# A change to a kernel

A Trainium2 kernel in Tile. Each change is traced through the code before it is run; then its result is given, and at the end why.

## The inputs

From the reference program:

~~~python
D_MODEL = 2048
BATCH = 1
SEQ = 128
DEPTH = 2
DEC_BATCH = 1
DEC_SEQ = 128
PAST_LEN = 128
GRID_W = 64
CHUNK = 128
QBLOCK = 128
A_WIDTH = 1024
A_GROUPS = 8
A_GDIM = A_WIDTH // A_GROUPS
NA_HEADS = 16
NA_HEAD_DIM = 64
NA_WIDTH = NA_HEADS * NA_HEAD_DIM
NA_KH_MAX = 8
NA_KW = 16
D_FF = 4 * D_MODEL
ROPE_THETA = 10000.0
EPS = 1e-6
N_MOD = 6
IN_COLS = 2 * A_WIDTH + 3 * NA_WIDTH + 2 * D_MODEL
SPLITS = [int(s) for s in np.cumsum([A_WIDTH, A_WIDTH, NA_WIDTH, NA_WIDTH, NA_WIDTH, D_MODEL])]
kernel_name = 'hybrid_gmlp_natten_prefix_diffusion_step'
_first_inputs = setup_inputs
_narrow_inputs = setup_inputs
~~~

The reference program's inputs, by name, type and shape:

~~~text
x_prompt: float32 [1, 128, 2048]
x_sample: float32 [1, 128, 2048]
cache_ctx_k: float32 [1, 2, 16, 128, 64]
cache_ctx_v: float32 [1, 2, 16, 128, 64]
c: float32 [1, 2048]
c_ctx: float32 [2048]
w_mod: float32 [2, 2048, 12288]
b_mod: float32 [2, 12288]
g_pre_mix: float32 [2, 2048]
g_post_mix: float32 [2, 2048]
g_pre_ffn: float32 [2, 2048]
g_post_ffn: float32 [2, 2048]
w_in: float32 [2, 2048, 9216]
sgu_ln_g: float32 [2, 1024]
sgu_ln_b: float32 [2, 1024]
sgu_w: float32 [2, 8, 128, 128]
sgu_b: float32 [2, 8, 128]
na_rpb: float32 [2, 16, 15, 31]
w_pa: float32 [2, 1024, 2048]
w_pb: float32 [2, 1024, 2048]
w_out: float32 [2, 2048, 2048]
w_ff1: float32 [2, 2048, 8192]
w_ff2: float32 [2, 8192, 2048]
~~~

## The kernel

This version passes the check below. Parts that the changes do not touch are left out, as marked.

~~~python
import numpy as np
import concourse.bass as bass
import concourse.tile as tile
from concourse import mybir
from concourse.masks import make_identity
F32 = mybir.dt.float32
BF16 = mybir.dt.bfloat16
F32R = mybir.dt.float32r
U8 = mybir.dt.uint8
AF = mybir.ActivationFunctionType
OP = mybir.AluOpType
AX = mybir.AxisListType
D = 2048
T = 256
DEPTH = 2
EPS = 1e-6
NEG = -3.0e38
# ... lines 18 to 24 stand in the diff
MOD_QUADS = []
for _l in range(DEPTH):
    for _ms in ((1, 0), (2,), (4, 3), (5,)):
        MOD_QUADS += [(_l, _m, _q) for _q in range(4) for _m in _ms]
BG_LIMIT = 5.0
# ... lines 30 to 56 stand in the diff
        self.after = 0
class Group:
    __slots__ = ("n", "tok", "rhs", "post", "ps", "part", "acc")
    def __init__(self, n, rhs, post, tok=False):
        self.n, self.rhs, self.post, self.tok = n, rhs, post, tok
        self.ps = self.acc = None
        self.part = False
def _metered(load, key, fn, fixed, per_k):
    def call(out, *a, **k):
        n = 1
        for d in out.shape[1:]:
            n *= d
        load[key] += fixed + per_k * n / 1000.0
        return fn(out, *a, **k)
    return call
class _Meter:
    def __init__(self, load, eng):
        self.load, self.eng = load, eng
    def __getattr__(self, name):
        fast = name in ("tensor_scalar", "tensor_copy")
        return _metered(self.load, "dve", getattr(self.eng, name), 0.08, 0.55 if fast else 1.05)
def body(tc, io):
# ... lines 79 to 99 stand in the diff
        return tinyp.tile([128, 16], F32, tag="tiny", name="tiny")[:, :n]
    def aux():
        return psa.tile([128, 512], F32, tag="aux", name="aux")
    def v4(t, n=4):
        return t.rearrange("p (b t) -> p b t", b=n)
    def f(t):
        return t.bitcast(F32)
    load = dict(dve=0.0, act=0.0)
    act = _metered(load, "act", nc.scalar.activation, 0.2, 0.83)
    dve = _Meter(load, nc.vector)
    tt = dve.tensor_tensor
    X = {}
    def load_x(src):
        for c in range(4):
            X[c] = v4(u4())
            nc.sync.dma_start(X[c], src[:, 4 * c:4 * c + 4, :])
# ... lines 116 to 126 left out
    sbc = cst.tile([128, 2, D], F32, name="sbc")
    c2 = sbc[:, 0, :32]
    nc.sync.dma_start(c2, io["c2"].rearrange("g (p f) -> (g p) f", f=32))
    act(c2, c2, AF.Silu)
    ident = cst.tile([128, 128], F32, name="ident")
    make_identity(nc, ident)
    ones = cst.tile([128, 128], F32, name="ones")
    dve.memset(ones, 1.0)
    epsb = cst.tile([128, 1], F32, name="epsb")
    dve.memset(epsb, EPS)
    neg = cst.tile([128, 1], F32, name="neg")
    dve.memset(neg, NEG)
# ... lines 139 to 144 stand in the diff
        return mv[:, l, m, kt, g:g + 1]
    def derive(l, m, k0, nk):
        ready.update((l, m, k) for k in range(k0, k0 + nk))
        d = mv[:, l, m, k0:k0 + nk, :]
        if m in (1, 4):
            g = gv[:, l, 0 if m == 1 else 2, k0:k0 + nk]
            dve.scalar_tensor_tensor(d, d, 1.0, g[:, :, None].to_broadcast([128, nk, 2]), op0=OP.add, op1=OP.mult)
        elif m in (2, 5):
            g = gv[:, l, 1 if m == 2 else 3, k0:k0 + nk]
            tt(d, d, g[:, :, None].to_broadcast([128, nk, 2]), op=OP.mult)
    def mod_dot(job):
        l, m, q, k = job.mod
        if k == 0:
            modacc[l, m] = tiny(16).rearrange("p (k h g) -> p k h g", k=4, h=2)
        part = modacc[l, m]
        for g in range(2):
            dve.scalar_tensor_tensor(job.raw if g else junk, job.raw, 1.0,
                                     sbc[:, g, 1024 * (k % 2):1024 * (k % 2) + 1024], op0=OP.mult, op1=OP.mult,
                                     accum_out=part[:, k // 2, k % 2, g:g + 1])
# ... lines 164 to 169 left out
    bg, bgm = [], []
    def pump(queue):
        if queue:
            try:
                next(queue[0])
            except StopIteration:
                queue.pop(0)
    def drain(queue):
        while queue:
            pump(queue)
# ... lines 180 to 182 left out
        for _ in range(FIN_LAG):
# ... lines 184 to 192 left out
        tt(d, d, bm, op=OP.add)
        derive(l, m, k0, nb)
    def mod_mm(job):
# ... lines 196 to 200 left out
        r = v4(job.raw, nk)
# ... lines 202 to 204 left out
                             start=kt < 4, stop=kt > 11, skip_group_check=True, tile_position=(0, 32 * c))
        if k0 + nk == 16:
            bgm.append(mod_fin(l, m, 4 * q + (2 * (k // 4) if job.fine else 0), nb, p))
    def mod_jobs(n):
        l, m, q = MOD_QUADS[n]
        return [Job(io["wm"][8 * n + k], mod=(l, m, q, k), fine=n < 2) for k in range(8)]
    def pair():
        return u4(F32R).rearrange("p (k h t) -> p k h t", k=2, h=2)
# ... lines 213 to 224 stand in the diff
    def spread(r):
        o = aux()
# ... lines 227 to 238 stand in the diff
        if first:
            tt(acc, s[:, 0, :], s[:, 1, :], op=OP.add)
        else:
            tt(s[:, 0, :], s[:, 0, :], s[:, 1, :], op=OP.add)
            tt(acc, acc, s[:, 0, :], op=OP.add)
    def h_part(todo, tiles, r2, l, ma, mb, c, steps, flush):
        def finish():
            t, hl, s, u = todo.pop(0)
            tt(hl[:, u, 1, :], t[:, s, :], f(hl[:, u, 0, :]), op=OP.subtract)
        t, hls = tiles
        for b0, n in steps:
            s = slice(b0, b0 + n)
            if r2 is not None:
                tt(t[:, s, :], X[c][:, s, :], r2[:, None, :T].to_broadcast([128, n, T]), op=OP.mult)
            for b in range(b0, b0 + n):
                for g in range(2):
                    w = t[:, b, 128 * g:128 * g + 128]
                    sc, sh = mat(l, ma, 4 * c + b, g), mat(l, mb, 4 * c + b, g)
                    if g == 0 or n == 1:
                        dve.tensor_scalar(w, w, sc, sh, op0=OP.mult, op1=OP.add)
                    else:
                        act(w, w, AF.Identity, scale=sc, bias=sh)
            hl, u = hls[b0 // 2], slice(b0 % 2, b0 % 2 + n)
            act(hl[:, u, 0, :], t[:, s, :], AF.Copy)
            todo.append((t, hl, s, u))
            if len(todo) > 1:
# ... lines 265 to 286 stand in the diff
        wh, wl = job.parts
        n = (2 if job.kh < 2 else 4) if G.part else 2 * G.n
        for j in range(2):
            kt = 2 * job.kh + j
# ... lines 291 to 297 stand in the diff
                    nc.tensor.matmul(o, hh, wl[:, j, :], start=False, stop=False)
                    nc.tensor.matmul(o, lo, wh[:, j, :], start=False, stop=last)
            else:
                hh, lo = hl[:, 0, :], hl[:, 1, :]
                for b in range(4):
                    o = G.ps[:, T * b:T * b + T]
                    s = slice(128 * b, 128 * b + 128)
                    kw = dict(skip_group_check=True)
                    nc.tensor.matmul(o, wh[:, j, s], hh, start=first and b % 2 == 0, stop=False, **kw)
                    nc.tensor.matmul(o, wh[:, j, s], lo, start=False, stop=False, **kw)
                    nc.tensor.matmul(o, wl[:, j, s], hh, start=False, stop=last, **kw)
    def gtiles(src, G):
        return [Job(src[k], G, k) for k in range(G.n)]
    def mixing(l, hs):
        S = {}
        st = S.setdefault
        pre, seq = [], []
        def open_layer():
            S["wsT"] = u4()
            nc.sync.dma_start(S["wsT"], io["wsT"][l])
            for n in ("lng", "lnb", "bs"):
                t = u4()
# ... lines 320 to 329 stand in the diff
            def post(ps):
                t = u4()
                act(t, ps, AF.Gelu_apprx_tanh)
                st("u", []).append(t)
                if a == 0:
                    open_layer()
                else:
                    bg.append(sgu())
            return post
# ... lines 339 to 385 left out
        def rope(ap):
            sh = v4(s2())
# ... lines 388 to 392 left out
        def post_q(a):
            def post(ps):
                t = u4()
                act(t, ps, AF.Copy, scale=0.125)
                st("q", []).append(v4(t))
                bg.append(rope(v4(t)[:, :, 128:]))
            return post
        def post_k(a):
            def post(ps):
                p = v4(ps)
                if a == 0:
                    S["kp"] = u4()
                t = v4(u4())
                nc.sync.dma_start(t[:, :, 128:], io["ckT"][l][:, 4 * a:4 * a + 4, :])
                act(t[:, :, :128], p[:, :, 128:], AF.Copy)
                act(v4(S["kp"], 8)[:, 4 * a:4 * a + 4, :], p[:, :, :128], AF.Copy)
                st("kx", []).append(t)
                bg.append(rope(t[:, :, :128]))
                if a == 1:
# ... lines 412 to 418 stand in the diff
                    S["cv"] = u4()
                    nc.sync.dma_start(S["cv"], io["cv"][l])
                for g in range(2):
                    act(S["v"][g][:, 512 * a:512 * a + 512], ps[:, 512 * g:512 * g + 512], AF.Copy)
                if a == 1:
                    nc.sync.dma_start(io["state_v"][l], S["v"][0])
                    bg.append(attention())
            return post
        def load_bias(t):
            b = s2()
            nc.sync.dma_start(b, io["bias"][l, t])
            S["bias", t] = b
        def attention():
            yb = [pair() for _ in range(4)]
            for t in range(4):
                a, b0 = t // 2, (2 * t) % 4
                sc = [aux(), aux()]
                q, kx = S["q"][a], S["kx"][a]
                for b in range(2):
                    for s in range(2):
                        rows = slice(64 * s, 64 * s + 64)
# ... lines 440 to 487 left out
            for t in range(2):
                sc = [aux(), aux()]
                kp = v4(S["kp"], 8)
                for b in range(4):
                    for s in range(2):
                        rows = slice(64 * s, 64 * s + 64)
# ... lines 494 to 502 left out
                for s in range(2):
                    for b in range(4):
                        i = 4 * s + b
                        act(p8[:, i, :], sc[s][:, 128 * b:128 * b + 128], AF.Exp, bias=mx[:, i:i + 1], scale=1.0,
                            accum_out=sm[:, i:i + 1])
# ... lines 508 to 528 left out
                for e in range(2):
                    act(yb[2 * t + e][:, :, 0, :128], v4(o)[:, 2 * e:2 * e + 2, :], AF.Copy)
                yield
                for e in range(2):
                    y = yb[2 * t + e]
                    tt(y[:, :, 1, :128], v4(o)[:, 2 * e:2 * e + 2, :], f(y[:, :, 0, :128]), op=OP.subtract)
            for n in ("q", "kx", "kp", "v", "cv"):
                del S[n]
            S["ybv"] += yb
        m, mg = {}, []
        def until(key):
            def go():
                while not S[key]:
# ... lines 542 to 560 stand in the diff
            return post
        def merge(t, ma):
            tt(t, t, ma, op=OP.add)
            yield
            yield
            for e in range(2):
                o = aux()
                for b in range(2):
                    for g in range(2):
                        c = 512 * g + 256 * e + 128 * b
                        nc.tensor.transpose(o[:, T * b + 128 * g:T * b + 128 * g + 128], t[:, c:c + 128], ident)
                hl = pair()
                act(hl[:, :, 0, :], v4(o, 2), AF.Copy, scale=0.5)
                yield
                yield
                dve.scalar_tensor_tensor(hl[:, :, 1, :], v4(o, 2), 0.5, f(hl[:, :, 0, :]), op0=OP.mult, op1=OP.subtract)
                mg.append(hl)
        def merged(n):
            def go():
# ... lines 580 to 591 stand in the diff
        fi = lambda n, post: gtiles(wi[l, n], Group(8, hs, post))
        for a in range(2):
            seq.append(gi(2 + a, post_av(a)))
        for a in range(2):
            seq.append(fi(a, post_au(a)))
        for a in range(2):
            seq.append(fi(4 + a, post_q(a)))
        for a in range(2):
            seq.append(fi(6 + a, post_k(a)))
        for a in range(2):
            seq.append(gi(8 + a, post_v(a)))
        for j in range(4):
            seq.append(gi(10 + j, post_gate("sg")))
            if j == 0:
                seq.append(until("yav"))
            seq.append(gtiles(io["pa"][l, j], Group(4, S["yav"], post_pa(j), True)))
        for j in range(4):
            seq.append(gi(14 + j, post_gate("sg")))
            if j == 0:
# ... lines 611 to 655 stand in the diff
                act(t, ps, AF.Relu)
                act(t, t, AF.Square)
                for h in range(2):
# ... lines 659 to 741 stand in the diff
        r = []
        for k in range(modi[0], modi[0] + n):
            r += [(j, MOD_ON_PE[k]) for j in mod_jobs(k)]
        modi[0] += n
        mods.extend(r)
        mloads.extend(j for j, _ in r)
        return r
    def lay(seq):
        for s in seq:
            if not isinstance(s, list):
# ... lines 752 to 759 stand in the diff
            pace(halves, k)
        return go
    def pace(halves, k):
        P["t0"], P["m0"] = P["t"], P["md"]
        P["ml"] = MOD_LIMIT[k]
        P["rate"] = (P["end"] - P["md"]) / (halves * PACE[k])
    def need(n):
        def go():
            while P["md"] < 8 * n:
                advance()
# ... lines 770 to 780 stand in the diff
        nc.sync.dma_start(ropec, io["rope"])
        start["m"] = u4()[:, :128]
        nc.sync.dma_start(start["m"], io["cmask"])
        nc.sync.dma_start(sd.rearrange("g (p f) -> (g p) f", f=32), c2)
    def start_mask():
        dve.tensor_copy(cmask, start["m"])
    start = {}
    def start_norm():
        acc = s2()[:, :T]
        for c in range(4):
            sq = u4()
# ... lines 792 to 802 left out
    def start_h(c, steps=((0, 1), (1, 1), (2, 2))):
        def go():
            drain(bgm)
            if steps[0][0] == 0:
                start["t"] = X[c], [pair(), pair()]
                hs[0].extend(start["t"][1])
            if P["cap"] == 0:
                P["cap"] = 1
                advance()
            h_part([], start["t"], None, 0, 1, 0, c, steps, True)
            P["cap"] = SPLIT_BUFS if c == 3 else START_SPLIT
# ... lines 814 to 817 left out
    def spread_s(force=False):
        while P["s"] and (force or P["t"] >= P["s0"]):
            g, k = P["s"].pop(0)
            nc.sync.dma_start(sbc[:, g, k], sd[g:g + 1, k].to_broadcast([128, 1024]))
            P["s0"] += S_STEP
    seqs = [mixing(0, hs[0]), ffn(0, hs[1]), mixing(1, hs[2]), ffn(1, hs[3])]
    lead = seqs[0][0][:LEAD]
    for gt in lead:
        gt[0].group.part = True
    def more(i, n, nxt):
        items.append(n)
        mloads.extend(j for j, _ in nxt[:n])
# ... lines 830 to 836 stand in the diff
    mloads[:] = [j for j, _ in nxt[:8]]
    nxt = nxt[8:]
    load_x(io["xT"])
    items += [4, start_norm, lambda: drain(bgm), 4, start_h(0, ((0, 1), (1, 1))), lambda: scale_x(1, 2, 3)]
    for i, gt in enumerate(lead):
        if i == LEAD - 1:
            items.append(start_h(0, ((2, 2),)))
        lead_job(gt[0])
        more(i, FINE_MODS[i], nxt)
    for q in range(4):
        for i, gt in enumerate(lead):
            if i == LEAD - 1 and q < 3:
                items.append(start_h(q + 1))
            for j in gt[2 * q:2 * q + 2] if q else gt[1:2]:
                lead_job(j)
            if i == 4 and q < 2:
                items.append(start_mask if q else start_rest)
            if q < 3:
                if i == 0:
                    nxt = take_quads(2)
# ... lines 857 to 917 stand in the diff
            if P["ns"] < P["nl"] and P["sp"] < P["cap"]:
                split(loads[P["ns"]])
                P["ns"] += 1
                P["sp"] += 1
                P["live"] -= 1
                moved = True
            if not moved:
                return
    def one_mod():
        j, on_pe = mods[P["md"]]
        if not on_pe:
# ... lines 929 to 955 stand in the diff
                    if load["dve"] < P["ml"]:
                        one_mod()
# ... lines 958 to 978 stand in the diff
def _tiles(w):
    n, g = w.shape[-2] // 256, w.shape[-1] // 512
    w = w.reshape(w.shape[:-2] + (n, 2, 128, g, 512))
    w = np.moveaxis(w, -2, -5)
    w = np.swapaxes(w, -3, -2)
    return np.ascontiguousarray(w).reshape(w.shape[:-2] + (1024,))
def _layout(I):
    f32 = np.float32
# ... lines 987 to 992 stand in the diff
    A["bmod"] = I["b_mod"].reshape(L, 6, 16, 128).transpose(3, 0, 1, 2)
    A["gv"] = np.stack([I["g_pre_mix"], I["g_post_mix"], I["g_pre_ffn"], I["g_post_ffn"]], axis=1).reshape(
        L, 4, 16, 128).transpose(3, 0, 1, 2)
    A["wi"] = _tiles(I["w_in"])
    A["pa"] = _tiles(I["w_pa"])
    A["pb"] = _tiles(I["w_pb"])
    A["wo"] = _tiles(I["w_out"])
    A["f1"] = _tiles(I["w_ff1"])
    A["f2"] = _tiles(I["w_ff2"])
    pe = _tiles(I["w_mod"]).reshape(L, 6, 4, 8, 128, 1024)
    fine = I["w_mod"][0][:, :2 * D].reshape(4, 4, 128, 2, 8, 256)[:, :, :, :, :2]
    fine = fine.transpose(3, 4, 0, 2, 1, 5).reshape(2, 8, 128, 1024)
# ... lines 1005 to 1017 left out
    cols = np.arange(64)
    cidx = np.clip(cols[None, :] - cols[:, None] + 15, 0, 30)
    rows = np.arange(2)
    ridx = rows[None, :] - rows[:, None] + 7
    bias = I["na_rpb"][:, :, ridx[:, None, :, None], cidx[None, :, None, :]]
    bias = bias.reshape(L, 4, 2, 2, 128, 128).transpose(0, 1, 4, 3, 2, 5)
# ... lines 1024 to 1026 left out
    A["cmask"] = np.tile(~ok, (2, 2)).astype(f32)
# ... lines 1028 to 1036 left out
        rope[p, 1] = np.sin(ang.astype(np.float64)) * (-1.0 if d % 32 < 16 else 1.0)
    A["rope"] = rope
    return {k: np.ascontiguousarray(v) for k, v in A.items()}
def kernel(**inputs):
    import concourse.bacc as bacc
    from concourse.bass_utils import run_bass_kernel_spmd
    arrays = _layout({k: np.asarray(v) for k, v in inputs.items()})
    nc = bacc.Bacc("TRN2", target_bir_lowering=False, num_devices=1)
# ... lines 1045 to 1056 stand in the diff
            np.ascontiguousarray(sk), np.ascontiguousarray(sv))
~~~

## The check

Each version is built for the chip and then run in the instruction-level simulator with its race detector on. The run must end, and the outputs must be finite and agree with the reference within bounds. A version can fail by a data race, a semaphore race, a deadlock, NaN or inf, wrong values, a read of memory that it has not written, or a refusal by the build. The simulator fills memory that was never written with NaN and refuses most reads of bytes that still belong to an earlier tile. Tile gives a tile its slot at its first write; tiles of one tag take their slots in the order in which the code first writes them, while other ready work may be reordered; a deadlock over slots is found when the kernel is built. The race detector takes semaphore waits and drains, with what follows from them, as order. Queue order serves between TensorE's matmuls and transposes, except in the row-tile case below; on another engine it does not order a compute instruction's write after an earlier compute instruction's read, whatever the distance. It also counts as data races, when nothing orders them, two engines on one PSUM bank and 32-partition quadrant, reads included; two matmuls from different row tiles of one tiling mode into one bank and quadrant; and two Pool instructions in which different Q7 cores both read or both write the same 16 partitions, the cores being counted from each operand's start partition. A wait on an engine's compute instruction covers its earlier compute instructions. Most reads of SBUF or PSUM bytes last written under another tensor's name are refused, padding included.

## Change 1, to the kernel above

~~~diff
--- before.py
+++ after.py
@@ -18,7 +18,8 @@
 RAW_BUFS = 6
 MOD_BUFS = 4
 SPLIT_BUFS = 4
-U4_BUFS = 25
+HELD = 8
+BUFS = 42
 S2_BUFS = 5
 LEAD = 7
 START_MODS = [2, 2, 2, 2, 4, 4, 0]
@@ -30,27 +31,20 @@
 MOD_LIMIT = [2.0, 2.0, 2.0, 2.0]
 START_SPLIT = 3
 FINE_MODS = [0, 4, 4, 0, 0, 0, 0]
-ENDS = [18, 30, 42, 48]
-PE_QUADS = set(range(11)) | {18, 19, 30, 31, 42, 43}
+ENDS = [20, 34, 44, 48]
+PE_QUADS = set(range(11)) | {18, 19}
 FIN_LAG = 4
 MOD_AGE = 4
 START_BUFS = 6
 PACE = [0.6, 0.92, 0.92, 0.92]
 S_START = 60
 S_STEP = 4
-X_STEPS = [[(0, 4)], [(0, 4)], [(0, 4)], [(0, 2), (2, 4)]]
-HOLD = 1
-H_STEPS = [3, 0, 0, 1]
-H_FLUSH = (2, 3)
-H_DRAIN = (2, 3)
-X_BUFS = 6
-X_LEAD = 16
-FILLS = [2, 2, 4, 2, 0, 0, 2, 2, 2]
 MOD_ON_PE = [n in PE_QUADS for n in range(48)]
 LAST = [11, 4, 11, 4]
+CHAIN_AT = (0, 1, 3, 4, 5, 6, 7, 8, 9, 10, 11, 12)
 SWAP16 = [i ^ 16 for i in range(32)]
 class Job:
-    __slots__ = ("src", "raw", "group", "kh", "parts", "mod", "fine", "after", "extra")
+    __slots__ = ("src", "raw", "group", "kh", "parts", "mod", "fine", "after")
     def __init__(self, src, group=None, kh=0, mod=None, fine=False):
         self.src, self.group, self.kh, self.mod, self.fine = src, group, kh, mod, fine
         self.raw = self.parts = None
@@ -79,21 +73,18 @@
     nc = tc.nc
     pools = [
         tc.tile_pool(name="const", bufs=1),
-        tc.tile_pool(name="raw", bufs=RAW_BUFS),
-        tc.tile_pool(name="mraw", bufs=MOD_BUFS),
-        tc.tile_pool(name="spl", bufs=SPLIT_BUFS),
-        tc.tile_pool(name="u4", bufs=U4_BUFS),
+        tc.tile_pool(name="u4", bufs=BUFS),
         tc.tile_pool(name="s2", bufs=S2_BUFS),
-        tc.tile_pool(name="tiny", bufs=12),
+        tc.tile_pool(name="tiny", bufs=16),
         tc.tile_pool(name="psm", bufs=2, space=bass.MemoryType.PSUM),
         tc.tile_pool(name="psa", bufs=4, space=bass.MemoryType.PSUM),
         tc.tile_pool(name="psd", bufs=1, space=bass.MemoryType.DRAM),
     ]
-    cst, rawp, mrawp, splp, u4p, s2p, tinyp, psm, psa, psd = [p.__enter__() for p in pools]
+    cst, u4p, s2p, tinyp, psm, psa, psd = [p.__enter__() for p in pools]
     ms = tc.manual_schedule()
     ms.__enter__()
-    def u4(dt=F32):
-        return u4p.tile([128, 1024], dt, tag="u4", name="u4")
+    def u4(dt=F32, name="u4"):
+        return u4p.tile([128, 1024], dt, tag="u4", name=name)
     def s2(dt=F32):
         return s2p.tile([128, 512], dt, tag="s2", name="s2")
     def tiny(n):
@@ -139,6 +130,8 @@
     sd = psd.tile([2, D], F32, name="sd")
     mv = cst.tile([128, DEPTH, 6, 16, 2], F32, name="mv")
     junk = cst.tile([128, 1024], BF16, name="junk")
+    dump = cst.tile([128, 512], BF16, name="dump")
+    gd = psd.tile([DEPTH, 2, 2, D], F32, name="gd")
     ready = set()
     def mat(l, m, kt, g):
         assert (l, m, kt) in ready
@@ -213,12 +206,8 @@
     def hi_lo(t, hl):
         act(hl[:, :, 0, :], t, AF.Copy)
         tt(hl[:, :, 1, :], t, f(hl[:, :, 0, :]), op=OP.subtract)
-    def ones_sum(o, t, first, last):
-        n = t.shape[1]
-        for b in range(n):
-            nc.tensor.matmul(o[:, :T], ones, t[:, b, :], start=first and b == 0, stop=last and b == n - 1)
     def rms_cols(src):
-        r = tiny(2)
+        r = tiny(src.shape[1])
         act(r, src, AF.Sqrt, bias=epsb, scale=1.0 / D)
         dve.reciprocal(r, r)
         return r
@@ -227,12 +216,6 @@
         for g in range(2):
             nc.tensor.transpose(o[:, 128 * g:128 * g + 128], r[:, g:g + 1].to_broadcast([128, 128]), ident)
         return o
-    def rms_diag(o):
-        d = tiny(2)
-        for g in range(2):
-            dve.scalar_tensor_tensor(junk[:, :128], o[:, 128 * g:128 * g + 128], 1.0, ident, op0=OP.mult, op1=OP.mult,
-                                     accum_out=d[:, g:g + 1])
-        return rms_cols(d)
     def fold(acc, sq, first):
         s = v4(sq)
         tt(s[:, 0:2, :], s[:, 0:2, :], s[:, 2:4, :], op=OP.add)
@@ -265,22 +248,13 @@
                 finish()
         while flush and todo:
             finish()
-    def h_steps(hs, r2, l, ma, mb):
-        todo = []
-        for c in range(4):
-            t, hls = v4(u4()), [pair(), pair()]
-            hs.extend(hls)
-            h_part(todo, (t, hls), r2, l, ma, mb, c, ((0, 1), (1, 1), (2, 2)) if c == 0 else ((0, 2), (2, 2)),
-                   c in H_FLUSH)
-            yield
     def split(job):
-        wh = splp.tile([128, 2, 512], F32R, tag="wh", name="wh")
-        wl = splp.tile([128, 2, 512], F32R, tag="wl", name="wl")
+        wh, wl = v4(u4(F32R, "wh"), 2), v4(u4(F32R, "wl"), 2)
         r = v4(job.raw, 2)
         act(wh, r, AF.Copy)
         tt(wl, r, f(wh), op=OP.subtract)
         job.parts = (wh, wl)
-    def mm_half(job):
+    def mm_half(job, gs=(0, 1)):
         G = job.group
         if G.ps is None:
             G.ps = psm.tile([128, 1024], F32, tag="mm", name="mm")
@@ -291,7 +265,7 @@
             hl = G.rhs[kt // 2][:, kt % 2]
             first, last = kt % n == 0, kt % n == n - 1
             if G.tok:
-                for g in range(2):
+                for g in gs:
                     o = G.ps[:, 512 * g:512 * g + 512]
                     hh, lo = (hl[:, h, 128 * g:128 * g + 128] for h in range(2))
                     nc.tensor.matmul(o, hh, wh[:, j, :], start=first, stop=False)
@@ -320,10 +294,10 @@
                 nc.sync.dma_start(t, io[n][l:l + 1, :].to_broadcast([128, 1024]))
                 S[n] = t
         def post_av(a):
-            def post(ps):
-                if a == 0:
+            def post(ps, gs):
+                if a == 0 and gs[0] == 0:
                     S["av"] = [u4(), u4()]
-                for g in range(2):
+                for g in gs:
                     act(S["av"][g][:, 512 * a:512 * a + 512], ps[:, 512 * g:512 * g + 512], AF.Gelu_apprx_tanh)
             return post
         def post_au(a):
@@ -412,7 +386,7 @@
                     nc.sync.dma_start(io["state_k"][l], S["kp"])
             return post
         def post_v(a):
-            def post(ps):
+            def post(ps, gs):
                 if a == 0:
                     S["v"] = [u4(), u4()]
                     load_bias(0)
@@ -542,19 +516,19 @@
                     pump(bg)
             return go
         def post_gate(key):
-            def post(ps):
+            def post(ps, gs):
                 t = u4()
                 act(t, ps, AF.Tanh, scale=0.5)
                 S[key] = t
             return post
         def post_pa(j):
-            def post(ps):
+            def post(ps, gs):
                 t = S.pop("sg")
                 dve.scalar_tensor_tensor(t, t, 1.0, ps, op0=OP.add, op1=OP.mult)
                 m[j] = t
             return post
         def post_pb(j):
-            def post(ps):
+            def post(ps, gs):
                 t = S.pop("sg")
                 dve.scalar_tensor_tensor(t, t, 1.0, ps, op0=OP.add, op1=OP.mult)
                 bg.append(merge(t, m.pop(j)))
@@ -580,12 +554,13 @@
                 while len(mg) < n:
                     pump(bg)
             return go
-        Y = {"y": [], "acc": None}
+        Y = new_out(l, 2)
         def post_out(o):
-            def post(ps):
+            def post(ps, gs):
                 if o == 0:
-                    load_x(io["xT"] if l == 0 else xd)
-                out_stats(Y, ps, o, l, 2)
+                    load_rows(io["x"] if l == 0 else xd)
+                for g in gs:
+                    out_stats(Y, ps[:, 512 * g:512 * g + 512], o, g)
             return post
         wi = io["wi"]
         gi = lambda n, post: gtiles(wi[l, n], Group(8, hs, post, True))
@@ -611,45 +586,43 @@
                 seq.append(until("ybv"))
             seq.append(gtiles(io["pb"][l, j], Group(4, S["ybv"], post_pb(j), True)))
         for o in range(4):
-            jobs = gtiles(io["wo"][l, o], Group(8, mg, post_out(o)))
+            jobs = gtiles(io["wo"][l, o], Group(8, mg, post_out(o), True))
             if o == 0:
                 for k in range(4):
                     seq += [merged(2 * k + 2), jobs[2 * k:2 * k + 2]]
             else:
                 seq.append(jobs)
         return seq, Y
-    def out_stats(Y, src, o, l, m, plus=None):
-        if o == 0:
-            Y["acc"] = s2()[:, :T]
-            act(tiny(1), epsb, AF.Sqrt)
-        sq = u4()
-        if o < 3:
-            if plus is not None:
-                tt(src, src, plus, op=OP.add)
-            act(sq, src, AF.Square)
-            fold(Y["acc"], sq, o == 0)
-        else:
-            ends = [slice(0, 512), slice(512, 1024)]
-            if plus is not None:
-                for e in ends:
-                    tt(src[:, e], src[:, e], plus[:, e], op=OP.add)
-            for e in ends:
-                act(sq[:, e], src[:, e], AF.Square)
-            for e in range(2):
-                s = v4(sq)[:, 2 * e:2 * e + 2, :]
-                tt(s[:, 0, :], s[:, 0, :], s[:, 1, :], op=OP.add)
-                tt(Y["acc"], Y["acc"], s[:, 0, :], op=OP.add)
-        if len(Y["y"]) <= o:
-            Y["y"].append(u4())
-        y = v4(Y["y"][o])
-        s = v4(src)
-        for b in range(4):
-            for g in range(2):
-                w = slice(128 * g, 128 * g + 128)
-                act(y[:, b, w], s[:, b, w], AF.Copy, scale=mat(l, m, 4 * o + b, g))
+    def new_out(l, m):
+        return {"l": l, "m": m, "st": [tiny(4) for _ in range(2)]}
+    def load_rows(src):
+        for o in range(4):
+            X[o] = v4(u4(), 2)
+            nc.sync.dma_start(X[o], src[:, o])
+    def load_gate(Y):
+        def go():
+            l, m = Y["l"], Y["m"]
+            o = aux()
+            nc.tensor.transpose(o[:32, :128], mv[:, l, m].rearrange("p k g -> p (k g)"), ident)
+            t = s2()[:32, :128]
+            act(t, o[:32, :128], AF.Copy)
+            d = gd[l, m // 3]
+            nc.sync.dma_start(d.rearrange("g (k p) -> k g p", p=128), t)
+            Y["y"] = []
+            for k in range(4):
+                y = v4(u4(), 2)
+                Y["y"].append(y)
+                for g in range(2):
+                    nc.sync.dma_start(y[:, g, :], d[g:g + 1, 512 * k:512 * k + 512].to_broadcast([128, 512]))
+        return go
+    def out_stats(Y, src, o, g):
+        act(dump, src, AF.Square, accum_out=Y["st"][g][:, o:o + 1])
+        y = Y["y"][o][:, g, :]
+        tt(y, src, y, op=OP.mult)
     def ffn(l, hs):
         seq = []
-        Y = {"y": [], "acc": None}
+        Y = new_out(l, 5)
+        acc = []
         def post_ff1(hid):
             def post(ps):
                 t = u4()
@@ -659,83 +632,101 @@
                     hid.append(pair())
                     hi_lo(v4(t)[:, 2 * h:2 * h + 2, :], hid[-1])
             return post
+        def post_ff1_rows(hid):
+            def turn(t, g):
+                yield
+                o = aux()
+                for b in range(4):
+                    nc.tensor.transpose(o[:, 128 * b:128 * b + 128], t[:, 128 * b:128 * b + 128], ident)
+                w = slice(128 * g, 128 * g + 128)
+                for e in range(2):
+                    act(hid[e][:, :, 0, w], v4(o)[:, 2 * e:2 * e + 2, :], AF.Copy)
+                yield
+                for e in range(2):
+                    tt(hid[e][:, :, 1, w], v4(o)[:, 2 * e:2 * e + 2, :], f(hid[e][:, :, 0, w]), op=OP.subtract)
+            def post(ps, gs):
+                for g in gs:
+                    if g == 0:
+                        hid.extend([pair(), pair()])
+                    t = s2()
+                    act(t, ps[:, 512 * g:512 * g + 512], AF.Relu)
+                    act(t, t, AF.Square)
+                    bg.append(turn(t, g))
+            return post
         def post_ff2(c, o):
-            def post(ps):
+            def post(ps, gs):
                 if c == 0:
-                    t = u4()
-                    act(t, ps, AF.Copy)
-                    Y["y"].append(t)
+                    acc.append(u4())
+                    act(acc[o], ps, AF.Copy)
                 elif c < 3:
-                    t = Y["y"][o]
-                    tt(t, t, ps, op=OP.add)
+                    tt(acc[o], acc[o], ps, op=OP.add)
                 else:
-                    out_stats(Y, Y["y"][o], o, l, 5, ps)
+                    for g in gs:
+                        w = slice(512 * g, 512 * g + 512)
+                        tt(acc[o][:, w], acc[o][:, w], ps[:, w], op=OP.add)
+                        out_stats(Y, acc[o][:, w], o, g)
             return post
         for c in range(4):
             hid = []
             for o in range(4):
-                seq.append(gtiles(io["f1"][l, 4 * c + o], Group(8, hs, post_ff1(hid))))
+                rows = c == o == 0
+                seq.append(gtiles(io["f1"][l, 4 * c + o],
+                                  Group(8, hs, (post_ff1_rows if rows else post_ff1)(hid), rows)))
             for o in range(4):
-                seq.append(gtiles(io["f2"][l, o, 8 * c:8 * c + 8], Group(8, hid, post_ff2(c, o))))
+                seq.append(gtiles(io["f2"][l, o, 8 * c:8 * c + 8], Group(8, hid, post_ff2(c, o), True)))
         return seq, Y
-    def boundary(Y, hs, nxt, spill=None):
-        B = {}
-        def fill(k):
-            for _ in range(FILLS[k] if nxt and k < len(FILLS) else 0):
-                advance()
-                one_mod()
-                if P["md"] % 8 == 0:
-                    next(bgm[-1], None)
-        def s1():
-            fill(0)
-            o = aux()
-            for g in range(2):
-                nc.tensor.matmul(o[:, 2 * g:2 * g + 2], Y["acc"][:, 128 * g:128 * g + 128], ones[:, 0:2],
-                                 start=True, stop=True)
-            fill(1)
-            B["r"] = spread(rms_cols(o[:, 0:4:2]))
-            fill(2)
-        def s2_():
-            o = B["r"]
-            for c in range(4):
-                y = v4(Y["y"][c])
-                xc = X[c]
-                sq = v4(u4()) if nxt else None
-                for b0, b1 in X_STEPS[c]:
-                    b = slice(b0, b1)
-                    tt(y[:, b, :], y[:, b, :], o[:, None, :T].to_broadcast([128, b1 - b0, T]), op=OP.mult)
-                    tt(xc[:, b, :], xc[:, b, :], y[:, b, :], op=OP.add)
-                    if nxt is None:
-                        nc.sync.dma_start(io["yT"][:, 4 * c + b0:4 * c + b1, :], xc[:, b, :])
-                        continue
-                    act(sq[:, b, :], xc[:, b, :], AF.Square)
-                    if c == b0 == 0:
-                        B["o"] = aux()
-                    ones_sum(B["o"], sq[:, b, :], c == b0 == 0, c == 3 and b1 == 4)
-                if spill is not None:
-                    nc.sync.dma_start(spill[:, 4 * c:4 * c + 4, :], xc)
-                if nxt is not None:
-                    fill(3 + c)
-        def s3():
-            cols = rms_diag(B["o"])
-            fill(7)
-            r2 = spread(cols)
-            fill(8)
-            B["h"] = h_steps(hs, r2, *nxt)
-            steps(H_STEPS[0])()
-            P["hold"] = False
-        def steps(n):
-            def go():
-                for _ in range(n):
-                    if B.setdefault("n", 0) in H_DRAIN:
-                        drain(bgm)
-                    B["n"] += 1
-                    next(B["h"])
-                fill(8 + B["n"])
-            return go
+    def chain(Y, hs, nxt, spill, g):
+        def rms(st):
+            s = tiny(1)
+            dve.tensor_reduce(s, st, axis=AX.X, op=OP.add)
+            return rms_cols(s)
+        r = rms(Y["st"][g])
+        yield
+        st = tiny(4)
+        for o in range(4):
+            x = X[o][:, g, :]
+            dve.scalar_tensor_tensor(x, Y["y"][o][:, g, :], r, x, op0=OP.mult, op1=OP.add)
+            if nxt is None:
+                nc.sync.dma_start(io["y"][:, o, g], x)
+                continue
+            act(dump, x, AF.Square, accum_out=st[:, o:o + 1])
+            if spill is not None:
+                nc.sync.dma_start(spill[:, o, g], x)
         if nxt is None:
-            return [s1, s2_]
-        return [s1, s2_, s3], steps
+            return
+        yield
+        r2 = rms(st)
+        yield
+        ln, ma, mb = nxt
+        w = slice(128 * g, 128 * g + 128)
+        def low(o, t):
+            for e in range(2):
+                hl = hs[2 * o + e]
+                tt(hl[:, :, 1, w], t[:, 2 * e:2 * e + 2, :], f(hl[:, :, 0, w]), op=OP.subtract)
+        t = None
+        for o in range(4):
+            xr = s2()
+            dve.tensor_scalar(xr, X[o][:, g, :], r2, None, op0=OP.mult)
+            if t is not None:
+                low(o - 1, t)
+            yield
+            if g == 0:
+                hs.extend([pair(), pair()])
+            ps = aux()
+            for b in range(4):
+                nc.tensor.transpose(ps[:, 128 * b:128 * b + 128], xr[:, 128 * b:128 * b + 128], ident)
+            t = v4(s2())
+            for b in range(4):
+                sc, sh = mat(ln, ma, 4 * o + b, g), mat(ln, mb, 4 * o + b, g)
+                src = v4(ps)[:, b, :]
+                if b % 2 == 0:
+                    dve.tensor_scalar(t[:, b, :], src, sc, sh, op0=OP.mult, op1=OP.add)
+                else:
+                    act(t[:, b, :], src, AF.Identity, scale=sc, bias=sh)
+            for e in range(2):
+                act(hs[2 * o + e][:, :, 0, w], t[:, 2 * e:2 * e + 2, :], AF.Copy)
+            yield
+        low(3, t)
     modi = [0]
     items, loads, mloads, mods = [], [], [], []
     def take_quads(n):
@@ -752,8 +743,15 @@
                 items.append(s)
                 continue
             for j in s:
-                items.append(j)
+                items.append((j, (0, 1), True))
                 loads.append(j)
+    def lay_halves(jobs, nows=None):
+        for g in range(2):
+            for k, j in enumerate(jobs):
+                if nows is not None:
+                    items.append(nows(8 * g + k))
+                items.append((j, (g,), g == 1))
+        loads.extend(jobs)
     def to_end(n, halves, k):
         def go():
             P["end"] = 8 * n
@@ -770,11 +768,17 @@
                 one_mod()
             drain(bgm)
         return go
-    def hold():
-        P["hold"] = True
-    def extra(n):
+    def cap(n):
         def go():
-            P["xb"] = n
+            P["cap"] = n
+        return go
+    chains = [[], []]
+    def step(g, n, *args):
+        def go():
+            if n == 0:
+                chains[g].append(chain(*args, g))
+            if n in CHAIN_AT and chains[g]:
+                pump(chains[g])
         return go
     hs = [[] for _ in range(2 * DEPTH)]
     def start_rest():
@@ -830,7 +834,7 @@
         del nxt[:n]
     def lead_job(j):
         j.after = len(mloads)
-        items.append(j)
+        items.append((j, (0, 1), True))
         loads.append(j)
     first = take_quads(2)
     mods[:] = nxt = [first[8 * m + 4 * c + k] for c in range(2) for m in range(2) for k in range(4)]
@@ -857,61 +861,47 @@
                     del mloads[-16:]
                 more(i, START_MODS[i], nxt)
     items.append(load_s)
-    xd = psd.tile([128, 16, T], F32, name="xd")
+    xd = psd.tile([128, 4, 2, 512], F32, name="xd")
     take_quads(len(MOD_QUADS) - 8)
     lay(seqs[0][0][LEAD:-LAST[0]])
-    items.append(need(12))
-    lay(seqs[0][0][-LAST[0]:])
-    items.insert(len(items) - HOLD, hold)
-    items.insert(len(items) - X_LEAD, extra(X_BUFS))
     for i in range(1, 5):
-        Y = seqs[i - 1][1]
+        seq, Y = seqs[i - 1]
+        items += [need((12, 24, 36, 48)[i - 1]), load_gate(Y)]
+        lay(seq[-LAST[i - 1]:-1])
+        items.insert(len(items) - 8, cap(HELD))
+        items.append(need(ENDS[i - 1]))
+        args = (Y, hs[i], (i // 2, 1, 0) if i % 2 == 0 else (i // 2, 4, 3), xd if i == 2 else None) if i < 4 else (
+            Y, None, None, None)
+        first = (lambda a: lambda p: (lambda: step(0, p - 8, *a)()))(args)
+        lay_halves(seq[-1], first)
         if i == 4:
-            items += boundary(Y, None, None)
+            items += [step(1, p, *args) for p in range(2)]
             break
-        nxt = (i // 2, 1, 0) if i % 2 == 0 else (i // 2, 4, 3)
-        items.append(need(ENDS[i - 1]))
-        chain, steps = boundary(Y, hs[i], nxt, xd if i == 2 else None)
-        items += chain
-        items.append(extra(0))
-        items.append(to_end(ENDS[i], 8 * (26 if i == 2 else 32), i))
-        first = seqs[i][0][0]
-        for j, n in zip(first, H_STEPS[1:]):
-            lay([[j]])
-            items.append(steps(n))
-        lay([first[len(H_STEPS) - 1:]])
+        def second(p, a=args):
+            def go():
+                step(0, p + 8, *a)()
+                step(1, p, *a)()
+            return go
+        lay_halves(seqs[i][0][0], second)
+        items.append(cap(SPLIT_BUFS))
+        items.append(to_end(ENDS[i], 8 * (24 if i == 2 else 30), i))
         lay(seqs[i][0][1:-LAST[i]])
-        items.append(need((0, 24, 36, 48)[i]))
-        lay(seqs[i][0][-LAST[i]:])
-        if i < 3:
-            items.insert(len(items) - HOLD, hold)
-            items.insert(len(items) - X_LEAD, extra(X_BUFS))
-    P = dict(nl=0, nm=0, ns=0, live=0, mlive=0, xlive=0, sp=0, cap=0, md=0, t=0, free=False, hold=False, xb=0, ml=0.0, t0=0, m0=0, rate=0.0, s0=S_START,
+    P = dict(nl=0, nm=0, ns=0, live=0, mlive=0, sp=0, cap=0, md=0, t=0, free=False, ml=0.0, t0=0, m0=0, rate=0.0, s0=S_START,
              s=[(g, slice(k, k + 1024)) for g in range(2) for k in (0, 1024)], end=8 * ENDS[0])
-    def fetch(j, pool, tag):
-        j.raw = pool.tile([128, 1024], F32, tag=tag, name=tag)
+    def fetch(j, name):
+        j.raw = u4(name=name)
         j.after = P["t"]
         nc.sync.dma_start(j.raw, j.src)
     def advance():
         while True:
             moved = False
-            if P["nm"] < len(mloads) and (P["mlive"] < MOD_BUFS or P["xlive"] < (START_BUFS if P["nm"] < 64 else P["xb"])):
-                j = mloads[P["nm"]]
-                j.extra = P["mlive"] >= MOD_BUFS
-                if j.extra:
-                    fetch(j, u4p, "u4")
-                    P["xlive"] += 1
-                else:
-                    fetch(j, mrawp, "mraw")
-                    P["mlive"] += 1
+            if P["nm"] < len(mloads) and P["mlive"] < MOD_BUFS + (START_BUFS if P["nm"] < 64 else 0):
+                fetch(mloads[P["nm"]], "mraw")
+                P["mlive"] += 1
                 P["nm"] += 1
                 moved = True
-            if P["hold"]:
-                if moved:
-                    continue
-                return
             if P["nl"] < len(loads) and P["live"] < RAW_BUFS and loads[P["nl"]].after <= P["nm"]:
-                fetch(loads[P["nl"]], rawp, "raw")
+                fetch(loads[P["nl"]], "raw")
                 P["nl"] += 1
                 P["live"] += 1
                 moved = True
@@ -929,27 +919,30 @@
             spread_s(True)
         (mod_mm if on_pe else mod_dot)(j)
         P["md"] += 1
-        P["xlive" if j.extra else "mlive"] -= 1
+        P["mlive"] -= 1
     def quota():
         return P["m0"] + P["rate"] * (P["t"] - P["t0"])
-    def ease():
+    def ease(n):
         for k in load:
-            load[k] = max(0.0, load[k] - 2.62)
+            load[k] = max(0.0, load[k] - 2.62 * n)
     for it in items:
-        advance()
         if callable(it):
+            if not P["free"]:
+                advance()
             it()
         elif isinstance(it, int):
             for _ in range(it):
                 advance()
                 one_mod()
         else:
+            advance()
+            job, gs, last = it
             pump(bgm)
             if max(load.values()) < BG_LIMIT:
                 pump(bg)
-            mm_half(it)
-            P["sp"] -= 1
-            P["t"] += 1
+            mm_half(job, gs)
+            P["sp"] -= last
+            P["t"] += len(gs) / 2 if job.group.tok else 1
             spread_s()
             if P["free"] and P["md"] < min(P["nm"], P["end"], quota()) and P["t"] - mods[P["md"]][0].after >= MOD_AGE:
                 if not mods[P["md"]][1]:
@@ -958,21 +951,22 @@
                 elif P["md"] + 1 < P["nm"] and P["t"] - mods[P["md"] + 1][0].after >= MOD_AGE:
                     one_mod()
                     one_mod()
-            ease()
-            G = it.group
-            if G.part and it.kh in (0, 1, 3, 5, 7):
-                if it.kh == 0:
+            ease(len(gs) / 2)
+            G = job.group
+            if G.part and job.kh in (0, 1, 3, 5, 7):
+                if job.kh == 0:
                     G.acc = u4()
                     act(G.acc, G.ps, AF.Copy)
                 else:
                     tt(G.acc, G.acc, G.ps, op=OP.add)
                 G.ps = None
-                if it.kh == 7:
-                    G.post(G.acc)
+                if job.kh == 7:
+                    G.post(*((G.acc, gs) if G.tok else (G.acc,)))
                     G.acc = None
-            elif it.kh == G.n - 1:
-                G.post(G.ps)
-                G.ps = None
+            elif job.kh == G.n - 1:
+                G.post(*((G.ps, gs) if G.tok else (G.ps,)))
+                if last:
+                    G.ps = None
     ms.__exit__(None, None, None)
     for p in reversed(pools):
         p.__exit__(None, None, None)
@@ -987,6 +981,7 @@
     L = DEPTH
     A = {}
     xx = np.concatenate([I["x_prompt"][0], I["x_sample"][0]], axis=0)
+    A["x"] = xx.reshape(2, 128, 4, 512).transpose(1, 2, 0, 3)
     A["xT"] = xx.T.reshape(16, 128, T).transpose(1, 0, 2)
     cc = np.stack([I["c_ctx"], I["c"][0]], axis=-1)
     A["cT"] = cc.reshape(16, 128, 2).transpose(1, 0, 2)
@@ -1045,12 +1040,12 @@
     io = {}
     for n, a in arrays.items():
         io[n] = nc.dram_tensor(n, a.shape, mybir.dt.from_np(a.dtype), kind="ExternalInput").ap()
-    for n, s in (("yT", (128, 16, T)), ("state_k", (DEPTH, 128, 1024)), ("state_v", (DEPTH, 128, 1024))):
+    for n, s in (("y", (128, 4, 2, 512)), ("state_k", (DEPTH, 128, 1024)), ("state_v", (DEPTH, 128, 1024))):
         io[n] = nc.dram_tensor(n, s, F32, kind="ExternalOutput").ap()
     with tile.TileContext(nc) as tc:
         body(tc, io)
     r = run_bass_kernel_spmd(nc, [arrays], core_ids=[0]).results[0]
-    y = r["yT"].transpose(2, 1, 0).reshape(T, D)
+    y = r["y"].transpose(2, 0, 1, 3).reshape(T, D)
     sk = r["state_k"].reshape(DEPTH, 2, 64, 8, 128).transpose(0, 3, 1, 4, 2).reshape(1, DEPTH, 16, 128, 64)
     sv = r["state_v"].reshape(DEPTH, 128, 16, 64).transpose(0, 2, 1, 3).reshape(1, DEPTH, 16, 128, 64)
     return (np.ascontiguousarray(y[None, :128]), np.ascontiguousarray(y[None, 128:]),
~~~

### Trace

1. Hunks in order.
- Constants: `BUFS = 42`, `HELD = 8`, new `ENDS`, `PE_QUADS`, `CHAIN_AT`; X_STEPS, FILLS and others go.
- Pools: raw, mraw and spl fold into tag u4; tiny 12 to 16.
- New const tile dump, new DRAM tile gd.
- `ones_sum`, `rms_diag`, `h_steps` go; `rms_cols` takes its width from the source.
- `split` takes u4 slots; `mm_half` takes `gs`.
- Posts of tok groups take `(ps, gs)`.
- w_out, w_ff2 and each layer's first f1 group become token-major.
- `load_gate`, `load_rows`, `out_stats`, `chain` replace `boundary`; `lay_halves`, `cap`, `step` order them.
- Fetch and item loop: mraw in u4, halves, `last`.
- Host: input x, output y in row layout.

2. Space. Before: raw 24 KiB, mraw 16, spl 2 tags x 4 x 4 = 32, u4 100, in all 172 KiB per partition. After: 42 x 4 = 168 KiB, plus dump at 1 KiB and four more tiny slots. The total falls. PSUM is unchanged: psm 2 x 2 banks plus psa 4 banks, eight in all.

3. Does every post get the arguments that it declares? The loop calls `G.post(*((G.ps, gs) if G.tok else (G.ps,)))`. The tok groups are av, v, gate, pa, pb, out, ff2 and the first f1 group; each takes gs. The others (au, q, k, plain ff1) take ps alone. The partial lead groups use the same form with G.acc. Agreed.

4. Half groups. `lay_halves` emits jobs 0..7 with gs (0,), then with (1,). In half 0 `start=first` at kt 0 clears only bank 0 of G.ps, and in half 1 only bank 1; kt 15 is last in each. The Trainium skill's PSUM page states that a first matmul clears its own 2 KiB bank over the written quadrants only, so half 1 cannot disturb half 0's sums. `G.ps = None` is under `if last`, so the tile survives to half 1, while the post for g=0 reads bank 0 and PE writes bank 1.

5. Do the split parts survive to half 1? `P["sp"] -= last` lowers sp only in half 1. At job 7 of half 0, eight jobs are held, and cap is 8, set eight jobs before the group. Job 7's split passes `sp < cap` with sp = 7. The next layer's first group then needs 8 as half 1 frees them one by one; `cap(SPLIT_BUFS)` comes after it. Parts exist at each use.

6. Chain timing. Chain 0 is created at n=0, before job 0 of half 1, after the half-0 post wrote the last of `st[0]` columns 0..3. Pumps fall at 0,1,3,...,12: twelve, against eleven yields and an end. n=1 updates X; n=3 makes r2; n=5 extends hs by two and writes hi for o=0; n=6 writes lo for o=0; n=7 hi of 1; n=8 lo of 1. The next group's job k runs just after n=8+k: job 0 reads hs[0] (lo at 6), job 2 hs[2] (lo at 8), job 4 hs[4] (lo at 10), job 6 hs[6] (lo at 12, its n being 14). Chain 1 writes columns 128..255 on the same timing relative to half 1 of that group, and its n=0 comes after the half-1 post. No read precedes its write.

7. Last boundary, nxt None. Chain 0 ends at n=1 after writing y; later steps find an empty list. Two trailing steps run chain 1. Y is stored `io["y"][:, o, g]`, host `transpose(2, 0, 1, 3)` gives (g, p, o, f), which matches x's layout.

8. Gate rows. `need` 12, 24, 36, 48 completes m=2 and m=5 before `load_gate`. MOD_QUADS per layer is 8, 4, 8, 4, so 12 and 24 are exact; ENDS 20, 34, 44 cover 20, 32, 44. The transpose gives 32 rows in (k g) order. The DMA writes the gd view [16, 2, 128] from t [32, 128]: the same 4096 elements in the same order, but of different rank. Would the builder refuse this? The Trainium skill does not say, and no printed line settles it. The reads are broadcasts of [1, 512] rows of the named DRAM tile, whose writer Tile tracks. The row o, column 512*o agrees with the output's o.

9. Slots at the mixing end: mg 8, X 4, y 4, splits 16, raw 6, mraw 4 = 42, exactly BUFS. In half 1 each job frees two parts and one mg, and refills take two; hs adds two at n=5 and two at n=7, so about 39 each time. Fits.

10. Slots at the ffn end: hid 8, X 4, y 4, acc[3] 1, splits 16, raw 6, mraw 4 = 43, one over; in group o=2 the count can reach 44. Does it lock? The blocked first write is a split or raw of a later job. What frees a slot is PE work of jobs already split, or a `mod_dot` on a loaded mraw; neither needs a new u4 tile. Half 0, its post (dump and y in place) and half 1 job 0 take none either. The modulation before half 0 at that point runs on DVE (quads 18, 19 fall in the first boundary), each dot returning a slot. A stall, not a cycle.

11. Slots mid-ffn: hs 8, hid 8, X 4, acc 4, t 1 = 25; at a post sp is 3, so 6 + 6 + 4 = 16 more, 41. Fits. The attention stretch lies in omitted lines, so its peak cannot be formed.

12. First f1 group by rows. `turn` needs three pumps per half and 24 jobs follow before f2 reads hid[0]. Pumping stops only while load is 5 or more; each job eases 2.62 against about 1.05 to 1.15 from a split and up to 2.3 from a dot gated at 2.0. The load falls under 5, so turns finish. hid indices 0 and 1 are appended at g=0 before other groups append.

13. `out_stats` from `post_out`: ACT reads PSUM into dump with the sum into a tiny column, DVE multiplies PSUM by SBUF y: one PSUM input, legal. X for layer 1 comes from xd, spilled by chain at i=2 in layout (p, o, g, f), the shape of `load_rows`.

14. Weighing. Nothing traced fails. Riskiest are the 43-slot moment, closed by PE work that frees `wh`/`wl` without needing u4, and the unequal DMA shapes, on which no rule is known. The forecast is a pass, with a lock over slots as the chief remaining doubt.

Verdict before the run: it passes the check (chance of passing: 69 in 100).

### Result

The version deadlocked.

~~~text
DeadlockException: Deadlock detected!
Tile wl_12955 (needed by I-12957, InstTensorTensor from kernel.py::64) is waiting for a slot of tag 'u4' of pool 'u4' (bufs=42); all of that tag's slots are held by mraw_12611, mraw_12670, mraw_12710, mraw_12753, raw_12844, raw_12862, raw_12880, raw_12898, raw_12916, raw_12934, u4_11616, u4_11619, u4_11885, u4_11888, u4_12151, u4_12154, u4_12421, u4_12424, u4_12432, u4_12435, u4_12438, u4_12441, u4_5507, u4_5509, u4_5511, u4_5513, u4_7901, wh_12822, wh_12840, wh_12858, wh_12876, wh_12894, wh_12912, wh_12930, wh_12954, wl_12823, wl_12841, wl_12859, wl_12877, wl_12895, wl_12913, wl_12931.
If the tiles on a line above must be live at the same time, raise bufs= for their tag or give some of them another tag.
  line 1045, in kernel: with tile.TileContext(nc) as tc:
~~~

## Trying a fix

The list holds eight `hid` pairs, four X, four y, `acc[3]` (u4_7901), eight `wh`, seven `wl`, six raw and four mraw: 42. Tile wl_12955 is the 43rd. It belongs to job 7 of the last w_ff2 group in layer 0, split just after the post of o=2. Step 10 counted 43 but called it a stall. Half 0 releases no part, its job 7 needs wl_12955, and half 1 comes after it; the next modulation dots stand behind the blocked subtract on DVE. So `BUFS = 42` with `HELD = 8` closes a cycle. One tile fewer must be live while eight pairs are held. Reading one raw tile less ahead then does this without more SBUF, whose left-out constants cannot be totalled, and keeps the held halves.

~~~diff
--- before.py
+++ after.py
@@ -901,5 +901,5 @@
                 P["nm"] += 1
                 moved = True
-            if P["nl"] < len(loads) and P["live"] < RAW_BUFS and loads[P["nl"]].after <= P["nm"]:
+            if P["nl"] < len(loads) and P["live"] < RAW_BUFS - (P["cap"] == HELD) and loads[P["nl"]].after <= P["nm"]:
                 fetch(loads[P["nl"]], "raw")
                 P["nl"] += 1
~~~

When the cap rises, splits bring `live` from 6 to 5 before job 7 is split, so the peak is 8 + 4 + 4 + 1 + 16 + 5 + 4 = 42; the mixing end needs 41. In group o=2 the wish is 43, but earlier jobs on PE free parts there. After `cap(SPLIT_BUFS)` the sixth raw returns at about 40. SBUF is unchanged. What remains is exact fit and faults later in the build or in the values, never yet run. Chance of passing: 77 in 100.

The patched version passed the check.

The pass confirms that one raw tile fewer while eight pairs are held removes the slot cycle, and that the check finds no second fault behind it. It does not prove other input shapes, and the patched version was not run on a chip. The patch cures the fault by lowering the peak to 42, which leaves no slot to spare. It gives up one tile of raw prefetch from `cap(HELD)` to `cap(SPLIT_BUFS)`, and keeps the halves and the merged tag.

## Why change 1 failed

The rule that decides the case is that a write waiting for a slot can go on only if some holder's last use can run without that write; the message, with every slot listed as held, shows that none could. Before the change `raw`, `mraw` and `spl` had pools of their own, so loads could not take a split's slot, and each job's parts had one reader, which released them before the next job.

On a chip. The build stops while the instructions are being ordered, so no program exists and nothing reaches a chip.

The trace in hindsight. Step 10 met the fault and dismissed it. It counted 43 correctly, then held that "What frees a slot is PE work of jobs already split, or a `mod_dot` on a loaded mraw".

The first part is true of group o=2, where each job is whole and its matmuls release its pair; that is why the count of 44 there could clear. It fails for o=3, where `items.append((j, (g,), g == 1))` gives every job a second reader.

The second part assumed that a dot can run before the split. The split is issued by the `advance()` in front of job 0 of half 0, and the next dots come after it. "Neither needs a new u4 tile" is true but is not the test: the releasing work must also be able to start. The sentence that half 0 and job 0 of half 1 "take none either" misleads in the same way: job 7 of half 0 needs `wl_12955`, and half 1 stands behind it on PE. Step 14 repeated the error. Step 5's "Parts exist at each use" fails as well: the `sp` counter admits the eighth split, but its `wl` never gets a slot.

Step 9's 42 at the mixing end is exact and holds: there is no `acc[3]` there, which is the extra slot. The patched version leaves that end at 41.

To carry over. A peak above `bufs` clears only if some holder's last use can run without the blocked write. Merging pools into one tag, or splitting a loop into passes that reread the same tiles, can take such uses away. Each holder's last use should be followed along its engine's queue and through what it depends on.
